# A change to a kernel

A Trainium2 kernel in Tile. Each change is traced through the code before it is run; then its result is given, and at the end why.

## The inputs

From the reference program:

~~~python
D_MODEL = 1024
BATCH = 1
SEQ = 2048
DEPTH = 1
CTX_LEN = 256
GRID_W = 64
N_MIXERS = 4
GROUP_W = D_MODEL // N_MIXERS
HEADS = 4
HEAD_V = GROUP_W // HEADS
HEAD_QK = HEAD_V // 2
N_DIR = 2
D_FF = 4 * D_MODEL
N_MOD = 6
CHUNK = 64
EPS = 1e-6
GN_EPS = 64e-5
M_INIT = -1e30
ML_SIZES = (HEADS * HEAD_QK, HEADS * HEAD_QK, GROUP_W, GROUP_W, N_DIR * HEADS, N_DIR * HEADS)
RW_DECAY_LORA = 64
RW_ICLR_LORA = 64
RW_GATE_LORA = 128
RW_DECAY_SCALE = math.exp(-0.5)
RW_SIZES = (GROUP_W, GROUP_W, GROUP_W, RW_DECAY_LORA, RW_ICLR_LORA, RW_GATE_LORA)
GLA_GATE_LORA = 16
GLA_LOGIT_NORM = 16.0
GL_SIZES = (HEADS * HEAD_QK, HEADS * HEAD_QK, GROUP_W, GLA_GATE_LORA, GROUP_W)
GD_CONV = 3
GD_SIZES = (3 * GROUP_W, GROUP_W, N_DIR * HEADS, N_DIR * HEADS)
ML_W = sum(ML_SIZES)
RW_W = sum(RW_SIZES)
GL_W = sum(GL_SIZES)
GD_W = sum(GD_SIZES)
P_IN = ML_W + RW_W + GL_W + GD_W
kernel_name = 'hybrid_mlstm_rwkv7_gla_gdn_prefix_block'
_first_inputs = setup_inputs
~~~

The reference program's inputs, by name, type and shape:

~~~text
x: float32 [1, 2048, 1024]
c: float32 [1, 1024]
ctx: float32 [1, 256, 1024]
c_ctx: float32 [1024]
ada_w: float32 [1, 1024, 6144]
ada_b: float32 [1, 6144]
norm1_w: float32 [1, 1024]
norm2_w: float32 [1, 1024]
w_in: float32 [1, 1024, 3632]
w_out: float32 [1, 1024, 1024]
ml_ig_b: float32 [1, 2, 4]
ml_fg_b: float32 [1, 2, 4]
ml_norm_w: float32 [1, 256]
rw_mu_prev: float32 [1, 1024]
rw_mu_next: float32 [1, 1024]
rw_w0: float32 [1, 2, 256]
rw_w_up: float32 [1, 2, 64, 256]
rw_a0: float32 [1, 2, 256]
rw_a_up: float32 [1, 2, 64, 256]
rw_g_up: float32 [1, 128, 256]
rw_k_k: float32 [1, 256]
rw_k_a: float32 [1, 256]
rw_r_k: float32 [1, 256]
rw_gn_w: float32 [1, 256]
rw_gn_b: float32 [1, 256]
gl_gate_up: float32 [1, 2, 16, 128]
gl_gate_b: float32 [1, 2, 128]
gl_norm_w: float32 [1, 256]
gd_conv_w: float32 [1, 3, 3, 768]
gd_a_log: float32 [1, 2, 4]
gd_dt_bias: float32 [1, 2, 4]
gd_norm_w: float32 [1, 256]
mlp_w1: float32 [1, 1024, 4096]
mlp_w2: float32 [1, 4096, 1024]
final_norm_w: float32 [1024]
~~~

## The kernel

This version passes the check below. Parts that the changes do not touch are left out, as marked.

~~~python
import collections
import math
from contextlib import ExitStack
from itertools import chain
import numpy as np
import concourse.bass as bass
import concourse.tile as tile
from concourse import mybir
F32 = mybir.dt.float32
F32R = mybir.dt.float32r
BF16 = mybir.dt.bfloat16
I32 = mybir.dt.int32
# ... lines 13 to 15 left out
PSUM = bass.MemoryType.PSUM
DRAM = bass.MemoryType.DRAM
D = 1024
L = 2304
NCTX = 256
NCH = 36
KT = 8
# ... lines 23 to 27 left out
SPAN = [(0, 4), (33, 36), (25, 33), (4, 11), (11, 19), (19, 25)]
# ... lines 29 to 33 left out
QT = (4, 5, 9, 11, 14, 16, 22)
# ... lines 35 to 38 left out
def host_constants():
# ... lines 40 to 44 left out
    for d in range(2):
        inc, st = incl[d].astype(np.float32), strict[d].astype(np.float32)
# ... lines 47 to 62 left out
PACK = [("cfm", (2, 8)), ("adabF", (48,)), ("k_ident", (128,)), ("k_headsel", (2,)), ("k_pairsel", (2,)), ("k_rm", (324,)),
# ... lines 64 to 69 left out
def host_layout(I):
    f = {k: np.asarray(v) for k, v in I.items()}
    A = {}
# ... lines 73 to 96 left out
    A["wgate"] = np.ascontiguousarray(w[:, gcol].reshape(KT, 128, 48).transpose(1, 0, 2))
# ... lines 98 to 104 left out
    cw = f["gd_conv_w"][0].reshape(9, 768)
    A["gconv"] = np.ascontiguousarray(cw.reshape(9, 6, 128).transpose(2, 1, 0))
    gb = np.zeros((128, len(CHUNKS), 4), np.float32)
    for r, (a, b) in enumerate(CHUNKS):
        for i, k in enumerate(("ml_ig_b", "ml_fg_b", "gd_a_log", "gd_dt_bias")):
# ... lines 110 to 120 stand in the diff
    A["fnw"] = _fm(f["final_norm_w"])
    A.update({"k_" + k: v for k, v in host_constants().items()})
    A["k_inc"] = np.concatenate([A.pop("k_inc0"), A.pop("k_inc1")], 1)
    A["pack"] = np.concatenate([A.pop(k).reshape(128, -1) for k, _ in PACK], 1)
    return {k: np.ascontiguousarray(v) for k, v in A.items()}
ORDER = mybir.DependencyInfo(mybir.DependencyClass.NoSync, mybir.DependencyReason.DATA)
SL = [slice(0, 64), slice(64, 128)]
C3 = "p (c t) -> p c t"
class Bank:
    def __init__(self, t):
        self.t, self.last = t, {}
class Kern:
    def __init__(self, ctx, tc, A, out):
        self.ctx, self.tc, self.nc, self.A, self.out = ctx, tc, tc.nc, A, out
        nc = self.nc
        self.V, self.S, self.G, self.T, self.DQ = nc.vector, nc.scalar, nc.gpsimd, nc.tensor, nc.sync
    def tt(self, o, a, b, op, e=None):
        return (e or self.V).tensor_tensor(out=o, in0=a, in1=b, op=op)
    def ts(self, o, a, s1, op0, s2=None, op1=None, e=None):
        if op1 is None:
            return (e or self.V).tensor_scalar(o, a, s1, None, op0)
        return (e or self.V).tensor_scalar(o, a, s1, s2, op0, op1)
    def stt(self, o, a, s, b, op0, op1):
        return self.V.scalar_tensor_tensor(o, a, s, b, op0, op1)
    def act(self, o, a, f, scale=1.0, bias=0.0, accum=None):
        if accum is not None:
            return self.S.activation(o, a, f, bias=bias, scale=scale, accum_out=accum)
        return self.S.activation(o, a, f, bias=bias, scale=scale)
    def dma(self, o, i, q=None):
        return (q or self.DQ).dma_start(out=o, in_=i)
# ... lines 151 to 154 left out
    def grp(self, t, par, mms):
        for k, (o, l, r) in enumerate(mms):
            i = self.T.matmul(o, l, r, start=k == 0, stop=k == len(mms) - 1)
            if k == 0:
                p = t.last.get(par)
                if p is not None:
                    self.tc.add_manual_dep(i.ins, p, ORDER, reason="one sum at a time in a bank")
        t.last[par] = i.ins.name
    def weave(self, t, mms):
        qs = [range(m[0].start // 32, m[0].stop // 32) for m in mms]
        left = collections.Counter(q for r in qs for q in r)
        for (rows, cols, l, r), quarters in zip(mms, qs):
            for q in quarters:
                left[q] -= 1
            prev = {t.last[q] for q in quarters if q in t.last}
            assert not prev or all(q in t.last for q in quarters)
            i = self.T.matmul(t.t[rows, cols], l, r, start=not prev, stop=not any(left[q] for q in quarters), skip_group_check=True)
            for p in prev:
                self.tc.add_manual_dep(i.ins, p, ORDER, reason="the first product of the bank's rows first")
            t.last.update({q: i.ins.name for q in quarters})
    def bank(self, pool, tag, nm, bufs=None):
        if bufs is None:
            return Bank(pool.tile([128, 512], F32, tag=tag, name=nm))
        return Bank(pool.tile([128, 512], F32, tag=tag, name=nm, bufs=bufs))
    def mm(self, o, l, r, start=True, stop=True):
        return self.T.matmul(o, l, r, start=start, stop=stop)
    def tr(self, o, i, n=128):
        b, m = i.base_partition(), i.shape[1]
        I = self.ident[b:b + n, b:b + n]
        if m < 128:
            return self.T.matmul(o, i, I, start=True, stop=True)
        return self.T.transpose(o, i, I)
    def inv_sqrt(self, o, m, t):
        self.tt(o, m, self.mhalf[:o.shape[0], :o.shape[1]], ALU.pow, e=self.G)
        self.tt(t, o, o, ALU.mult)
        self.stt(t, t, -0.5, m, ALU.mult, ALU.mult)
# ... lines 191 to 204 left out
    def consts(self):
        A, c = self.A, self.ctx.enter_context(self.tc.tile_pool(name="const", bufs=1))
        self.cp = c
        pk = c.tile([128, sum(math.prod(x) for _, x in PACK)], F32, name="pack")
# ... lines 209 to 219 left out
        self.first = v["k_first"]
# ... lines 221 to 237 left out
        self.reg = c.tile([128, 2, 2, NCH], F32, name="reg")
        self.leg = c.tile([128, 2, NCH], F32, name="leg")
        self.fs = [c.tile([128, NCH], F32, name=f"fs{d}") for d in range(2)]
    def scratch(self):
        dp = self.ctx.enter_context(self.tc.tile_pool(name="scr", bufs=1, space=DRAM))
        X = self.X = {}
        self.slot = lambda d, i: 20 + i if d else i + 6 if i < 7 else i - 7
        def mk(n, shape):
            X[n] = dp.tile(list(shape), F32, name="x_" + n)
        for r, (t0, n) in enumerate(ROUNDS):
# ... lines 248 to 252 left out
            mk(f"rows{r}", (2, nch, 2, 2, 5, 64))
            mk(f"bg{r}", (2, 4 * nch, 2, 64))
            mk(f"rbr{r}", (128, n))
# ... lines 256 to 262 stand in the diff
        mk("sN", (3, 4, 2, 8, 4160))
        mk("sX", (3, 2, 4, 2, 8, 4160))
        mk("mix", (128, NCH, 4, 2, 64))
    def fill(self):
        X = self.X
        z, one = (self.sp.tile([128, 1024], F32, tag=x, name="s_" + x, bufs=self.sb[x]) for x in ("s_b", "s_x"))
# ... lines 269 to 275 stand in the diff
        for i in range(3):
            for x in range(2):
                f = X["sX"][i, x].rearrange("u m c f -> (u m c f)")
                self.dma(f.rearrange("(p a f) -> p a f", p=128, a=4), zb)
    def silu_small(self, p, o, x, nm):
        mk = lambda k: p.tile(list(x.shape), F32, name=k + nm)
# ... lines 282 to 285 left out
        self.V.reciprocal(n, e)
        self.tt(o, x, n, ALU.mult)
    def phase0(self):
# ... lines 289 to 292 left out
        with self.tc.tile_pool(name="p0", bufs=1) as p:
            cr = p.tile([16, 128], F32, name="crow")
# ... lines 295 to 325 left out
        bufs = [self.wst.tile([128, 1024], F32, tag=t, name="adaw", bufs=self.wb) for t in ("wst", "whi", "wlo") for _ in range(2)]
# ... lines 327 to 366 left out
        return self.pp.tile([128, 260], F32, tag="c1", name=nm, bufs=5)
# ... lines 368 to 446 left out
        self.tt(wl, w, hi.bitcast(F32), ALU.subtract, e=lo)
        return hi, wl
    def dense(self, o, pairs, start=True, stop=True):
        n = len(pairs)
        first = None
        for k, (ah, al, bh, bl) in enumerate(pairs):
            m = self.mm(o, ah, bh, start and k == 0, False)
            first = first or m
# ... lines 455 to 457 left out
    def fm_tile(self, i, r=None, m=128):
# ... lines 459 to 463 left out
        both = r == 1 and i not in QT
# ... lines 465 to 471 left out
    def tm_pair(self, i, r=None):
# ... lines 473 to 481 left out
        for o in range(0, self.cols[None].stop, 256):
            b = self.bank(self.pd, "pd", "ps_z")
            for a in range(2):
                t = slice(o + 128 * a, o + 128 * a + 128)
                mms = []
# ... lines 487 to 495 left out
    def together(self, gens):
# ... lines 497 to 501 left out
        yield from gens[0]
# ... lines 503 to 506 left out
    def tm_put(self, st, dst, n):
        m = n // 2
        self.dma(dst[:2 * m].rearrange("(i c) t w -> (c t) i w", c=2), st[:, :m])
        if n % 2:
# ... lines 511 to 517 stand in the diff
        st = self.t2("tm")
        ws = self.windows(nch)
        for i, a in enumerate(ws):
            self.tr(ps[:, 128 * i:128 * i + 128], src[:, 64 * a:64 * a + 128])
        n = 128 * len(ws)
        self.act(st[:, :n], ps[:, :n], AF.Copy)
        self.tm_out(st[:, :n].rearrange("p (i r w) -> p i r w", r=2, w=64), dst[:nch, :, :, f0:f0 + 64], nch)
    def scan_add(self, o, x, m, rev):
        p, n = x.shape
        if rev:
            o, x = o[:, ::-1], x[:, ::-1]
        b0 = x.base_partition()
        w = m.shape[1]
# ... lines 531 to 533 left out
    def gates(self, parts):
        l, w = self.tokens(parts)
        self.gz = self.gp.tile([48, 512], F32, tag="gz", name="gz")
        self.act(self.gz[:, :w], self.fm_tile(None, None, 48)[:48], AF.Copy)
# ... lines 538 to 545 left out
            s = self.X[f"grow{r}"][row + 4 * d:row + 4 * d + 4, :].rearrange("h (c t) -> (h c) t", t=64)
            self.dma(t[64 * d:64 * d + n, :], s)
# ... lines 548 to 558 stand in the diff
        r, i = self.part(c)
        return self.X[f"bg{r}"][d].rearrange("(r f c) k t -> r f c k t", r=2, f=2)[par, :, i:]
    def gd_scalars(self, r):
        nch = ROUNDS[r][1] // 64
        X = self.X
# ... lines 564 to 573 left out
        rows = self.gp.tile([128, 3, 64], F32, tag="gs_rows", name="gs_rows", bufs=1)
        bg = self.gp.tile([128, 2, 64], F32, tag="gs_bg", name="gs_bg", bufs=1)
        eg = mk("eg")
# ... lines 577 to 594 left out
        tot, st = mk("tot", 4), mk("st", 4)
        for d in range(2):
            sl = SL[d]
# ... lines 598 to 610 left out
        for d in range(2):
# ... lines 612 to 615 left out
            self.col_out(r, d, 320, [eg[p], bg[p, 1], bg[p, 0]])
    def col_out(self, r, d, f0, srcs):
# ... lines 618 to 621 left out
        for k, s in enumerate(srcs):
            for p in SL:
                self.tr(ps[p, k], s, np_)
        st = self.gp.tile([128, 8, 3, 2], F32, tag="gs_cols", name="gs_cols", bufs=2)[:, :nch]
        for par, p in enumerate(SL):
            h = 2 * nch * par
# ... lines 628 to 634 stand in the diff
        cv = self.pp.tile([128, 512], F32, tag="cv", name="cv", bufs=2)
        cw = self.vec["gconv"]
        if r == 0:
# ... lines 638 to 640 left out
            self.act(cx[:, 1:257], ps, AF.Copy)
            o, th = cv[:, 0:256], cx
            for j in range(3):
                if j == 0:
                    self.ts(o, cx[:, 0:256], cw[:, ti, 3:4], ALU.mult)
                else:
                    self.stt(o, cx[:, j:j + 256], cw[:, ti, 3 + j:4 + j], o, ALU.mult, ALU.add)
            n = 256
        else:
# ... lines 650 to 656 left out
            new = img[:, n0:n0 + nn, 1:65]
# ... lines 658 to 664 left out
                self.G.tensor_copy(img[:, 0:2, 1:65], self.gcar["L"][ti].rearrange(r2, b=64))
            if "R" in HAVE[r]:
                self.G.tensor_copy(img[:, n0 + nn:n0 + nn + 2, 1:65], self.gcar["R"][ti].rearrange(r2, b=64))
# ... lines 668 to 705 left out
    def tm_tiles(self, i, chunks, dst, f0, fill, r=None):
        banks = self.tm_pair(i, r)
        st = self.t4("tm").rearrange("p (i r w) -> p i r w", r=2, w=128)
# ... lines 709 to 727 left out
    def v_tiles(self, r, i, c0):
        def fill(o, ps):
            self.act(o, ps, AF.Copy)
        yield from self.tm_tiles(i, [*range(*CHUNKS[r], 4)], self.X["tm"], c0, fill, r)
    def gd_k(self, r):
        X = self.X
        c0, c1 = SPAN[r]
        for ft in range(2):
# ... lines 736 to 740 left out
    def gd_vq(self, r):
        X = self.X
        c0, c1 = SPAN[r]
        for ft in range(2):
# ... lines 745 to 753 left out
    def rw_mix(self, r, wi, ti, own=None):
        c0, mp, mn = self.rc0[:, ti:ti + 1], self.vec["mup"][:, ti:ti + 1], self.vec["mun"][:, ti:ti + 1]
# ... lines 756 to 761 left out
        p0 = 64 if s0 > a else 1
# ... lines 763 to 769 left out
            self.G.tensor_copy(zb[:, 0:65], self.rcar["L"][ti])
        if "R" in HAVE[r]:
            self.G.tensor_copy(zb[:, n0 + nn:n0 + nn + 65], self.rcar["R"][ti])
# ... lines 773 to 780 left out
    def rw_round(self, r, *between):
        hasq = r > 0
# ... lines 783 to 791 left out
        for ft in range(2):
# ... lines 793 to 810 left out
    def rw_group(self, r, ft, c0, c1, k, kk, wa, rr, v, gl):
        X = self.X
        hasq = r > 0
        nc_ = c1 - c0
# ... lines 815 to 821 left out
        for d in range(2):
# ... lines 823 to 856 left out
            ke = self.t2("ke").rearrange("p (a c t) -> p a c t", a=2, t=64)[:, :, :nc_]
            self.tt(ke.rearrange("p a c t -> p c a t"), f4[:, :, 0:2, :], end.unsqueeze(3).to_broadcast([128, nc_, 2, 64]), ALU.mult)
            pt = self.psum("ps_ke").rearrange("p (i r x w) -> p i r x w", r=2, x=2, w=64)
            for i, b in enumerate(ws):
                for x in range(2):
                    self.tr(pt[:, i, :, x], ke[:, x, b:b + 2].rearrange("p c t -> p (c t)"))
            st = self.t2("st").rearrange("p (i r x w) -> p i r x w", r=2, x=2, w=64)
            flat = "p i r x w -> p (i r x w)"
            self.act(st[:, :len(ws)].rearrange(flat), pt[:, :len(ws)].rearrange(flat), AF.Copy)
            o = self.td[d] + 128 * ft
            self.tm_out(st.rearrange("p i r x w -> p i r (x w)"), X["tm"][c0:c1, :, :, o:o + 128], nc_)
        pv = self.psum("ps_v").rearrange("p (w i d) -> p w i d", w=2, d=128)
        vt = self.t1("vt")[:, :256].rearrange("p (i d) -> p i d", d=128)
        fs = slice(128 * ft, 128 * ft + 128)
        for i, b in enumerate(ws):
            t = slice(a0 + 64 * b, a0 + 64 * b + 128)
            self.tr(pv[:, 0, i], v[:, t])
            if hasq:
# ... lines 875 to 881 stand in the diff
        self.stt(kts[0], rr[:, a0:a0 + n], self.vec["rrk"][:, ft:ft + 1], kts[0], ALU.mult, ALU.mult)
        pb = self.psum("ps_bon")
        for i, b in enumerate(ws):
            self.mm(pb[:, 2 * i:2 * i + 2], kts[0][:, 64 * b:64 * b + 128], self.headsel)
        bo = self.small(4, "bon")
        self.V.tensor_copy(bo, pb[:, 0:4])
        bo = bo.rearrange("p (i r) -> p i r", r=2).unsqueeze(3).to_broadcast([128, 2, 2, 64])
        g = pv[:, 1]
        gw, gb = (self.rgn[:, x, ft:ft + 1].to_broadcast([128, 2, 128]) for x in range(2))
        s2 = self.t2("s2").rearrange("p (i r x d) -> p i r x d", r=2, x=2, d=64)
        s0, s1 = s2[:, :, :, 0], s2[:, :, :, 1]
        self.tt(s0, r4(g), r4(gw), ALU.mult)
        self.tt(s1, r4(vt), bo, ALU.mult, e=self.G)
        self.tt(s1, s1, r4(gb), ALU.add, e=self.G)
        self.tt(s1, s1, r4(g), ALU.mult)
        self.tm_out(s2.rearrange("p i r x d -> p i r (x d)"), X["gat"][c0:c1, :, :, 896 + 128 * ft:1024 + 128 * ft], nc_)
    def ml_round(self, r):
        X = self.X
        t0, n = ROUNDS[r]
        cs = slice(t0 // 64, (t0 + n) // 64)
        nc_ = n // 64
        if r:
            q = self.t4("mq").rearrange("p (c x t) -> p c x t", x=2, t=64)[:, :nc_]
# ... lines 905 to 907 left out
            self.dma(X["fm"][:, cs, 17:19].rearrange("p c x t -> p c (x t)"), q.rearrange("p c x t -> p c (x t)"))
            yield
        k = self.t2("mk")[:, :n]
        self.act(k, self.fm_tile(17, r), AF.Copy)
        if r:
# ... lines 913 to 919 stand in the diff
        bias = self.vec["gbias"][:, r]
        ig, fg, e, b, m = (self.gtile(x) for x in ("x", "bl", "u", "a", "s2"))
# ... lines 922 to 928 left out
        self.stt(fg, fg, 0.0, e, ALU.min, ALU.subtract)
        for d in range(2):
            self.scan_add(b[SL[d]], fg[SL[d]], self.rm64, d == 1)
        self.tt(fg, fg, self.first, ALU.add)
# ... lines 933 to 943 left out
    def ml_final(self, d, r):
        X = self.X
        t0, n = ROUNDS[r]
        nch = n // 64
        c0 = t0 // 64
# ... lines 949 to 974 left out
        re = self.gp.tile([32, 2, 64], F32, tag="mf_re", name="mf_re", bufs=1)[:np_]
# ... lines 976 to 988 left out
    def gl_round(self, r):
        X = self.X
        t0, n = ROUNDS[r]
        cs = slice(t0 // 64, (t0 + n) // 64)
        nc_ = n // 64
# ... lines 994 to 1003 left out
        for d in range(2):
# ... lines 1005 to 1027 left out
            for h in range(0, nc_, 4):
                w = min(4, nc_ - h)
                y = self.t4("lq2").rearrange("p (c i x t) -> p c i x t", i=2, x=2, t=64)[:, :w]
                for i, u in enumerate((x, G)):
                    for p_ in range(2):
                        self.stt(y[:, :, i, p_], c3(u)[:, h:h + w], self.pairsel[:, p_:p_ + 1], c3(q)[:, h:h + w],
                                 ALU.mult, ALU.mult)
                for i, o in enumerate((self.slot(d, 4), self.slot(d, 11))):
                    self.dma(X["fm"][:, t0 // 64 + h:t0 // 64 + h + w, o:o + 2].rearrange("p c a t -> p c (a t)"),
                             y[:, :, i].rearrange("p c x t -> p c (x t)"))
            self.act(e, e, AF.Exp, scale=-1 / 16.0)
# ... lines 1039 to 1045 stand in the diff
        self.wst, self.hp, self.pd = pool("wst", bufs=1), pool("hp", bufs=1), pool("pd", bufs=2, space=PSUM)
        self.mcar, self.memo, self.pairs, self.kept = {}, {}, {}, []
        self.wi, self.wb, self.b2 = 0, 2, 7
        self.side = iter(())
    def phase_pools(self, es, n, lb, pb, *more):
        def pool(k, **kw):
            return es.enter_context(self.tc.tile_pool(name=n + k, reuse_waits="tile", **kw))
# ... lines 1053 to 1069 left out
    def round_(self, i, rw_done):
# ... lines 1071 to 1076 left out
        def first(r):
# ... lines 1078 to 1081 left out
        yield from self.together([first(r) for r in parts])
        rw_done()
        yield from self.together([chain(self.ml_round(r), self.gl_round(r)) for r in parts])
# ... lines 1085 to 1094 left out
    def solve(self, units, tags, fe):
        X, R = self.X, range
# ... lines 1097 to 1101 left out
        def find():
# ... lines 1103 to 1105 left out
            v3 = lambda t: t[:np_].rearrange("p (j i) -> p j i", i=32)
# ... lines 1107 to 1111 left out
            for j in R(31):
                ni, nc_ = 31 - j, j + 1
# ... lines 1114 to 1125 left out
    def solve_prep(self, d, c0, sN, A, B):
        X, R = self.X, range
# ... lines 1128 to 1130 left out
        for x, o in ((0, self.slot(d, 1)), (2, self.slot(d, 8))):
            self.dma(ab[:, :, x:x + 2].rearrange("p c a t -> p c (a t)"), X["fm"][:, c0:c0 + 2, o:o + 2].rearrange("p c a t -> p c (a t)"))
        self.dma(gk.rearrange("p c f t -> p c (f t)"), X["fm"][:, c0:c0 + 2, 13:15].rearrange("p c f t -> p c (f t)"))
        gr = B[:, 0:512].rearrange("p (f c k t) -> p f c k t", c=2, k=2, f=2)
        for par in R(2):
            two = any(a <= c0 < b - 1 for a, b in CHUNKS)
            for c in ([slice(0, 2)] if two else [slice(0, 1), slice(1, 2)]):
                n = c.stop - c.start
                i = self.bg_of(c0 + c.start, d, par)[:, 0:n].rearrange("f c k t -> f (c k t)").unsqueeze(0)
# ... lines 1140 to 1146 stand in the diff
        for c in R(2):
            for f in R(2):
                for p in SL:
                    lr = (ab[p, c, x] for x in ((f, 2 + f) if d == 0 else (2 + f, f)))
                    self.mm(ps[p, 0, c, f], *lr)
                for p in SL:
                    self.mm(ps[p, 1, c, f], gk[p, c, f], gk[p, c, f])
        self.act(nt[:, 0], ps[:, 0], AF.Copy, scale=-1.0)
        bc = [128, 2, 2, 64]
        col = lambda k: gc[:, :, k].unsqueeze(3).to_broadcast(bc)
# ... lines 1157 to 1163 left out
        for par in R(2):
            self.dma(sN[par, :, :4096].rearrange("c (j i) -> j c i", i=64), n3[SL[par]])
    def solve_post(self, d, c0, sN, sD, sT, A, B):
        X, R = self.X, range
        v = lambda t: t[:, :4096].rearrange("c (j i) -> j c i", i=64)
        T = A[:, 0:512].rearrange("p (c i) -> p c i", i=64)
        st, sx = (sT, sD) if d == 0 else (sD, sT)
# ... lines 1171 to 1179 stand in the diff
        p1, p2 = ps[:, 0], ps[:, 1]
        lh = [(up(par, 0), up(par, 1)) for par in R(2)]
        for c in R(8):
            for lo, hi in lh:
                self.mm(p1[hi, c], nb[lo, c], xb[lo, c] if d == 0 else T[lo, c, h[0]])
        for lo, hi in lh:
            self.act(z[hi], p1[hi], AF.Copy)
        for c in R(8):
            for lo, hi in lh:
                if d == 0:
                    self.mm(p2[lo, c], z[hi, c], T[hi, c, h[1]])
                else:
                    self.mm(p2[hi, c], xb[hi, c], z[hi, c])
        for lo, hi in lh:
# ... lines 1194 to 1197 left out
    def scan_pools(self):
# ... lines 1199 to 1201 left out
        self.kp, self.wp = pool("kp", bufs=1), pool("wp", bufs=1)
# ... lines 1203 to 1210 left out
        for d in range(2):
            bufs = []
            for i in range(2):
                t = self.kp.tile([128, 2, 64], F32, name=f"glS{d}{i}")
                self.G.memset(t, 0.0)
                bufs.append(t)
            self.glS.append(bufs)
            t = self.state[d] = self.state_tile()
            self.G.memset(t, 0.0)
# ... lines 1220 to 1226 stand in the diff
        return self.wp.tile([128] + shape, F32, tag=nm, name=nm, bufs=bufs or 2)
    def by_half(self, t, src):
        for h, p in enumerate(SL):
            self.dma(t[p], src[:, h])
    def group(self, d, c0):
        X, R, sl = self.X, range, SL
        assert (d, c0 // 2) in self.solved and all((d, r) in self.finals for r, (a, n) in enumerate(ROUNDS) if a <= 64 * c0 < a + n)
# ... lines 1234 to 1257 stand in the diff
        for h, p in enumerate(sl):
            self.dma(rw[p].rearrange("p f k t -> p (f k t)"), i[h:h + 1].to_broadcast([64, 640]))
# ... lines 1260 to 1269 stand in the diff
        f2, g2 = sl, [slice(128, 192), slice(192, 256)]
        s3 = "p (f d) -> p f d"
        gv, gk, mk = tms[:, 0:128], tms[:, 128:256], tms[:, 256:320]
        re, lk = tmd[:, 0:256].rearrange("p (f x d) -> p f x d", x=2, f=2), tmd[:, 256:320]
        gc, mc = (tmd[:, x:x + 6].rearrange("p (k f) -> p k f", k=3) for x in (320, 326))
        gr = lambda k: rw[:, :, k]
        cr = lambda ft: slice(128 + 64 * ft, 192 + 64 * ft)
        cl = lambda ft: slice(256 + 64 * ft, 320 + 64 * ft)
        cm = lambda ft: slice(384 + 65 * ft, 449 + 65 * ft)
        b = self.bank(self.qa, "att", "ps_att", 1).t
        rk = b[:, 0:256].rearrange("p (a t) -> p a t", t=64)
        ra, pk = (b[:, x:x + 128].rearrange("p (f t) -> p f t", f=2) for x in (256, 384))
# ... lines 1282 to 1300 stand in the diff
        bc = lambda t, k, w=64: t[:, k].unsqueeze(2).to_broadcast([128, 2, w])
        v3 = lambda t: t.rearrange(s3, f=2)
        ng = self.neg[d].unsqueeze(1).to_broadcast([128, 2, 64])
        if hasq:
            ga = self.wt("ga", [2, 64])
# ... lines 1306 to 1322 stand in the diff
        self.tt(v3(mke), v3(mk), bc(mc, 1, 32), ALU.mult)
        if hasq:
            md = self.wt("md", [2, 64])
            self.tt(md, gr(1), bc(mc, 0), ALU.subtract)
            self.tt(md, md, ng, ALU.add)
# ... lines 1328 to 1343 stand in the diff
                    self.mm(ps[p0:p0 + 32, :, i0:i1], ka[sl[par], 6, 32 * jh:32 * jh + 32], ka[sl[par], 4:6, i0:i1])
            def keep(p, hh):
                m = self.inc[d][p, hh].unsqueeze(1).to_broadcast([p.stop - p.start, 2, 32])
                self.V.copy_predicated(lS[p, :, hh], m, ps[p, :, hh])
# ... lines 1348 to 1399 stand in the diff
        if second:
            gat = self.lt("gat", [GC, 1152])
            self.by_half(gat[:, 0], X["gat"][c0])
# ... lines 1403 to 1418 stand in the diff
                self.act(dn, b.t[:, 0:130:129], AF.Abs)
                self.tt(dn, dn, mc[:, 2], ALU.max)
                self.V.reciprocal(dn, dn)
                self.tt(y, v3(b.t[:, 1:129]), dn.unsqueeze(2).to_broadcast([128, 2, 64]), ALU.mult)
                if second:
                    self.tt(y, y, v3(yp[:, 0, 0]), ALU.add, e=self.G)
            else:
# ... lines 1426 to 1428 left out
                else:
                    self.act(y, b.t[:, 0:384], AF.Copy)
# ... lines 1431 to 1452 left out
        self.V.reduce_sum(s1, yr, axis=AX.X)
        self.stt(yr, s1.unsqueeze(3).to_broadcast([128, GC, 2, 64]), -1.0 / 64, yr, ALU.mult, ALU.add)
        self.act(sq, y, AF.Square)
        self.V.reduce_sum(ss, sq, axis=AX.X)
# ... lines 1457 to 1469 left out
    def tails(self, blocks):
        A, X, R = self.A, self.X, range
# ... lines 1472 to 1476 left out
        def up(f0, h, fin=iter(())):
# ... lines 1478 to 1494 left out
        def down(f0, aa, x1, qs=R(4), rms=None):
            for q in qs:
                w = self.load_w(A["w2"][f0 // FG, q], 128, self.G if q % 2 else None)
                ps = [ps5("ps_a") for _ in R(2)]
                for x, i in ((0, R(3)), (1, R(2)), (0, R(3, 4)), (1, R(2, 4))):
                    m = self.dense(ps[x], [(w[0][:, 2 * k + x], w[1][:, 2 * k + x]) + aa[k] for k in i], i[0] == 0, i[-1] == FG - 1)
                    if rms and q == 3 and x == 1 and i[0] == 0:
                        self.tc.add_manual_dep(m.ins, rms, ORDER, reason="the next block's norm first")
# ... lines 1503 to 1516 left out
        prev = None
        fin = iter(())
        for parts in blocks:
# ... lines 1520 to 1529 left out
            for m in R(4):
# ... lines 1531 to 1540 left out
                for x in R(2):
                    nw = self.vec["nw"][:, m, x:x + 1]
# ... lines 1543 to 1569 left out
            prev = tok, aa, x1
        yield from down(32 - FG, *prev[1:])
        yield from final(prev[0], prev[2])
def interleave(gen, queue, steps, n, lo=0.0, hi=1.0, extra=()):
# ... lines 1574 to 1588 left out
def body(ctx, tc, A, out):
# ... lines 1590 to 1618 left out
    with ExitStack() as both:
        K.sp = both.enter_context(tc.tile_pool(name="sp", bufs=1))
        with ExitStack() as es:
# ... lines 1622 to 1645 left out
            def r4():
                finals((F, 5), (B, 5), (B, 4))
                solves([(B, 24), (F, 18), (B, 22), (F, 20)], [(B, 20), (F, 22), (B, 18), (F, 24)], [(B, 6), (B, 4)], beside=True)
                finals((F, 2), (F, 1), (B, 3))
# ... lines 1650 to 1664 left out
    A = {n: nc.dram_tensor(n, a.shape, mybir.dt.from_np(a.dtype), kind="ExternalInput").ap() for n, a in arrays.items()}
# ... lines 1666 to 1671 left out
~~~

## The check

Each version is built for the chip and then run in the instruction-level simulator with its race detector on. The run must end, and the outputs must be finite and agree with the reference within bounds. A version can fail by a data race, a semaphore race, a deadlock, NaN or inf, wrong values, a read of memory that it has not written, or a refusal by the build. The simulator fills memory that was never written with NaN and refuses most reads of bytes that still belong to an earlier tile. Tile gives a tile its slot at its first write; tiles of one tag take their slots in the order in which the code first writes them, while other ready work may be reordered; a deadlock over slots is found when the kernel is built.

## Change 1, to the kernel above

~~~diff
--- before.py
+++ after.py
@@ -110,11 +110,11 @@
             for d in range(2):
                 gb[64 * d:64 * d + 4 * (b - a), r, i] = np.repeat(f[k][0][d][[0, 2, 1, 3]], b - a)
     A["gbias"] = gb
-    A["nw"] = np.stack([f[k][0].reshape(2, 2, 64)[:, ::-1].transpose(0, 2, 1).reshape(128, 2)
+    A["nw"] = np.stack([f[k][0].reshape(2, 2, 64).transpose(0, 2, 1).reshape(128, 2)
                         for k in ("ml_norm_w", "gl_norm_w", "gd_norm_w")], 1)
     A["ggup"] = np.ascontiguousarray(f["gl_gate_up"][0][:, :, p32].transpose(1, 0, 2))
     A["ggb"] = np.ascontiguousarray(f["gl_gate_b"][0][:, p32].T)
-    wo = f["w_out"][0].reshape(4, 2, 2, 64, 1024)[[0, 2, 3, 1]][:, :, ::-1].transpose(0, 2, 1, 3, 4).reshape(KT, 128, 1024)
+    wo = f["w_out"][0].reshape(4, 2, 2, 64, 1024)[[0, 2, 3, 1]].transpose(0, 2, 1, 3, 4).reshape(KT, 128, 1024)
     A["wout"] = np.ascontiguousarray(wo.reshape(KT, 128, 8, 128).transpose(2, 1, 0, 3))
     A["w1"] = np.ascontiguousarray(f["mlp_w1"][0].reshape(KT, 128, 32, 128).transpose(2, 1, 0, 3))
     A["w2"] = np.ascontiguousarray(f["mlp_w2"][0].reshape(8, 4, 128, 4, 2, 128).transpose(0, 3, 2, 1, 4, 5).reshape(8, 4, 128, 8, 128))
@@ -256,7 +256,7 @@
         mk("sc", (16, 128))
         mk("m_fs", (2, 4, NCH))
         mk("tm", (NCH, 64, 2, 1370))
-        self.td = 386, 1038
+        self.td = 0, 1038
         mk("gat", (NCH, 64, 2, 1152))
         mk("fm", (128, NCH, 33, 64))
         mk("t64", (2, 18, 128, 512))
@@ -269,7 +269,7 @@
         self.G.memset(z[:, :520], 0.0)
         self.G.memset(one[:, :NCH], 1.0)
         for ft in range(2):
-            c = 256 + 129 * ft
+            c = 588 + 129 * ft
             for par, p in enumerate(SL):
                 self.dma(X["tm"][:, :, par, c:c + 1].rearrange("c t o -> t c o"), one[p, :NCH].unsqueeze(2))
         zb = z[:, :520].unsqueeze(1).to_broadcast([128, 4, 520])
@@ -511,7 +511,7 @@
             self.dma(dst[n - 1], st[SL[1], m])
     def tm_out(self, st, dst, n):
         for par in range(2):
-            self.tm_put(st[:, :, par], dst[:, :, 1 - par], n)
+            self.tm_put(st[:, :, par], dst[:, :, par], n)
     def to_tm(self, src, dst, f0):
         nch = src.shape[1] // 64
         ps = self.psum("ps_tm")
@@ -548,11 +548,7 @@
     def row_out(self, r, d, k0, t, p0):
         n, k1 = ROUNDS[r][1] // 32, k0 + t.shape[1]
         o = self.X[f"rows{r}"][d]
-        if k0 < 2:
-            for par in range(2):
-                self.dma(o[:, 1 - par, :, k0].rearrange("c f t -> f c t"), t[p0 + n * par:p0 + n * par + n, 0])
-        else:
-            self.dma(o[:, :, :, k0:k1].rearrange("c h f k t -> (h f) c (k t)"), t[p0:p0 + 2 * n].rearrange("p k t -> p (k t)"))
+        self.dma(o[:, :, :, k0:k1].rearrange("c h f k t -> (h f) c (k t)"), t[p0:p0 + 2 * n].rearrange("p k t -> p (k t)"))
     def part(self, c):
         return next((r, c - a) for r, (a, b) in enumerate(CHUNKS) if a <= c < b)
     def bg_of(self, c, d, par):
@@ -628,7 +624,7 @@
             self.act(st[p], ps[p, :, h:h + 2 * nch].rearrange("p k (f c) -> p c k f", f=2), AF.Copy)
         for par, p in enumerate(SL):
             f = self.td[d] + f0
-            o = self.X["tm"][a:b, :, 1 - par, f:f + 6].rearrange("c t w -> t c w")
+            o = self.X["tm"][a:b, :, par, f:f + 6].rearrange("c t w -> t c w")
             self.dma(o, st[p].rearrange("p c k f -> p c (k f)"))
     def gd_conv(self, r, wi, ti):
         ps = self.fm_tile(wi, r)
@@ -875,7 +871,7 @@
                 self.mm(pv[:, 1, i], gl[:, t], self.rgup[:, fs])
         self.act(vt, pv[:, 0], AF.Copy)
         r4 = lambda t: t.rearrange("p i (r d) -> p i r d", r=2)
-        self.tm_out(r4(vt), X["tm"][c0:c1, :, :, 64 * ft:64 * ft + 64], nc_)
+        self.tm_out(r4(vt), X["tm"][c0:c1, :, :, 332 + 64 * ft:396 + 64 * ft], nc_)
         if not hasq:
             return
         self.tt(kts[0], kts[0], kts[1], ALU.add)
@@ -913,7 +909,7 @@
             self.dma(X["fm"][:, cs, 19], k.rearrange(C3, t=64))
         self.to_tm(k, X["tm"][t0 // 64:], 974)
         yield
-        yield from self.v_tiles(r, 18, 257)
+        yield from self.v_tiles(r, 18, 589)
     def ml_scalars(self, r):
         X = self.X
         np_ = ROUNDS[r][1] // 16
@@ -1039,7 +1035,7 @@
             self.tt(e, e, k, ALU.mult)
             self.dma(X["fm"][:, cs, self.slot(d, 6)], c3(e))
             yield
-        yield from self.v_tiles(r, 24, 128)
+        yield from self.v_tiles(r, 24, 460)
     def common_pools(self):
         def pool(n, **kw):
             return self.ctx.enter_context(self.tc.tile_pool(name=n, **kw))
@@ -1140,7 +1136,7 @@
                 self.dma(gr[SL[par], :, c].rearrange("p f c k t -> p f (c k t)"), i.to_broadcast([64, 2, 128 * n]))
         gc = self.sp.tile([128, 12], F32, tag="gc", name="gc", bufs=2).rearrange("p (c k f) -> p c k f", c=2, k=3)
         for par in R(2):
-            self.dma(gc[SL[par]].rearrange("p c k f -> p c (k f)"), X["tm"][c0:c0 + 2, :, 1 - par, self.td[d] + 320:self.td[d] + 326].rearrange("c t w -> t c w"))
+            self.dma(gc[SL[par]].rearrange("p c k f -> p c (k f)"), X["tm"][c0:c0 + 2, :, par, self.td[d] + 320:self.td[d] + 326].rearrange("c t w -> t c w"))
         row = lambda k: gr[:, :, :, k].rearrange("p f c t -> p c f t")
         nt = B[:, 512:1024].rearrange("p (m c f t) -> p m c f t", m=2, c=2, f=2)
         ps = self.bank(self.qa, "yy", "ps_n", 1).t.rearrange("p (m c f t) -> p m c f t", m=2, c=2, f=2)
@@ -1171,9 +1167,9 @@
         xb, nb = (A[:, x:x + 256].rearrange("p (c i) -> p c i", i=32) for x in (512, 768))
         z = B[:, :256].rearrange("p (c i) -> p c i", i=32)
         h = [slice(0, 32), slice(32, 64)]
-        up = lambda par, x: slice(64 * (1 - par) + 32 * x, 64 * (1 - par) + 32 * x + 32)
+        up = lambda par, x: slice(64 * par + 32 * x, 64 * par + 32 * x + 32)
         for par in R(2):
-            self.dma(T[SL[1 - par]], v(st[par]))
+            self.dma(T[SL[par]], v(st[par]))
             self.dma(xb[up(par, d)], v(sx[par])[h[d], :, h[d]])
             self.dma(nb[up(par, 0)], v(sN[par])[h[0], :, h[1]])
         ps = self.bank(self.qa, "yy", "ps_s", 1).t.rearrange("p (x c i) -> p x c i", x=2, i=32)
@@ -1220,7 +1216,7 @@
         self.met, self.done, self.solved = set(), set(), set()
         self.finals = set()
     def state_tile(self):
-        return self.wp.tile([128, 2, 514], F32, tag="St", name="St", bufs=4)
+        return self.wp.tile([128, 514], F32, tag="St", name="St", bufs=4)
     def lt(self, nm, shape, bufs=None):
         return self.lp.tile([128] + shape, F32, tag=nm, name=nm, bufs=bufs or self.lb.get(nm, self.lb.get("", 2)))
     def wt(self, nm, shape, bufs=None):
@@ -1234,24 +1230,15 @@
         s = self.ngr[d]
         self.ngr[d] += 1
         hasq = c0 >= 4
-        other = sl[::-1]
         st = self.state[d]
-        L = self.lt("L", [2, 10, 64])
-        lo, w = (0, 6) if hasq else (1, 2)
-        for par in R(2):
-            o = self.slot(d, 7 + lo)
-            self.dma(L[sl[par], par, lo:lo + w], X["fm"][sl[par], c0, o:o + w])
-        for par in R(2):
-            self.dma(st[other[par], par, 128:514], X["tm"][c0, :, 1 - par, 0:386])
-        kc = self.lt("kc", [14, 64])
-        ka, cfm = (kc[:, 7:14], kc[:, 0:7]) if d else (kc[:, 0:7], kc[:, 7:14])
+        fm = self.lt("fm", [20, 64])
+        ff, ka, cfm = (fm[:, x:x + n] for x, n in (((14, 6), (7, 7), (0, 7)) if d else ((0, 6), (6, 7), (13, 7))))
         if hasq:
-            o = 13 if d else 6
-            self.dma(kc, X["fm"][:, c0, o:o + 14])
+            o = 13 if d else 0
+            self.dma(fm, X["fm"][:, c0, o:o + 20])
         else:
-            o = self.slot(d, 0)
-            self.dma(ka[:, :4], X["fm"][:, c0, o:o + 4])
-            self.dma(cfm[:, :2], X["fm"][:, c0, 13:15])
+            for t, o in ((ff[:, 1:3], self.slot(d, 8)), (ka[:, :4], self.slot(d, 0)), (cfm[:, :2], 13)):
+                self.dma(t, X["fm"][:, c0, o:o + t.shape[1]])
         rw = self.lt("rw", [2, 5, 64])
         r, i = self.part(c0)
         i = X[f"rows{r}"][d, i].rearrange("h f k t -> h (f k t)")
@@ -1260,10 +1247,11 @@
         X64 = self.lt("t64", [2, 2, 64])
         i = X["t64"][d, c0 // 2].rearrange("p (m c w) -> p m c w", m=2, c=2)
         self.dma(X64.rearrange("p m f t -> p m (f t)"), i[:, :, c0 % 2])
-        tm = self.lt("tm", [652])
-        o = 718 if d else 386
-        self.by_half(tm, X["tm"][c0, :, :, o:o + 652])
-        tms, tmd = (tm[:, 0:320], tm[:, 320:652]) if d else (tm[:, 332:652], tm[:, 0:332])
+        tm = self.lt("tm", [1038])
+        o = 332 if d else 0
+        self.by_half(tm, X["tm"][c0, :, :, o:o + 1038])
+        vs, tms, tmd = (tm[:, x:y] for x, y in (((0, 386), (386, 706), (706, 1038)) if d else ((332, 718), (718, 1038), (0, 332))))
+        Lt, Lq = self.lt("Lt", [8, 64]), self.lt("Lq", [4, 64])
         second = c0 in self.met
         if hasq:
             self.met.add(c0)
@@ -1282,19 +1270,16 @@
         lo, w = (0, 2) if hasq else (1, 1)
         for ft in R(2):
             x, n = (2 * ft, 2) if hasq else (1 + ft, 1)
-            both = [(p, q, L[p, par]) for par, (p, q) in enumerate(zip(sl, other))]
-            for p, q, l in both:
-                self.mm(rk[q, x:x + n], ka[p, 3 * ft], l[:, x:x + n])
+            for p in sl:
+                self.mm(rk[p, x:x + n], ka[p, 3 * ft], ff[p, x:x + n])
             if hasq:
-                for p, q, l in both:
-                    self.mm(ra[q, ft], ka[p, 1 + ft], l[:, 3 * ft])
-                for p, q, l in both:
-                    self.mm(pk[q, ft], cfm[p, ft], cfm[p, 2 + ft])
+                for p in sl:
+                    self.mm(ra[p, ft], ka[p, 1 + ft], ff[p, 3 * ft])
+                for p in sl:
+                    self.mm(pk[p, ft], cfm[p, ft], cfm[p, 2 + ft])
         m3 = self.rwm[d].rearrange("p (a t) -> p a t", t=64)
         x = slice(0, 4) if hasq else slice(1, 3)
-        for par in R(2):
-            q = other[par]
-            self.tt(L[q, par, x], rk[q, x], m3[q, x], ALU.mult)
+        self.tt(Lt[:, x], rk[:, x], m3[:, x], ALU.mult)
         if hasq:
             ara = self.wt("ara", [2, 64])
             self.tt(ara, ra, m3[:, 0:1].to_broadcast([128, 2, 64]), ALU.mult)
@@ -1306,17 +1291,12 @@
             self.tt(ga, gr(0), bc(gc, 1), ALU.subtract)
             self.tt(ga, ga, ng, ALU.add)
             self.act(ga, ga, AF.Exp)
-            for par in R(2):
-                q = other[par]
-                self.tt(L[q, par, 6:8], ga[q], pk[q], ALU.mult)
+            self.tt(Lt[:, 4:6], ga, pk, ALU.mult)
         kw = self.wt("kw", [2, 64])
         self.tt(kw, cfm[:, 0:2], gr(2), ALU.mult)
         if hasq:
-            for par in R(2):
-                p = sl[par]
-                k2 = "p (k f) t -> p k f t"
-                self.tt(L[p, par, 6:10].rearrange(k2, k=2), cfm[p, 2:6].rearrange(k2, k=2), rw[p, :, 3:5].rearrange("p f k t -> p k f t"),
-                        ALU.mult)
+            k2 = "p (k f) t -> p k f t"
+            self.tt(Lq.rearrange(k2, k=2), cfm[:, 2:6].rearrange(k2, k=2), rw[:, :, 3:5].rearrange("p f k t -> p k f t"), ALU.mult)
         vb, ke, mke = self.wt("vb", [128]), self.wt("ke", [128]), self.wt("mke", [64])
         self.tt(v3(vb), v3(gv), bc(gc, 2), ALU.mult)
         self.tt(v3(ke), v3(gk), bc(gc, 0), ALU.mult)
@@ -1328,16 +1308,14 @@
             self.act(md, md, AF.Exp)
             b = self.bank(self.qa, "att", "ps_ml", 1).t
             pm, ps = (b[:, x:x + 128].rearrange("p (f t) -> p f t", f=2) for x in (0, 128))
-            for par in R(2):
-                self.mm(pm[other[par]], cfm[sl[par], 6], cfm[sl[par], 4:6])
-            for par in R(2):
-                q = other[par]
-                self.tt(L[q, par, 8:10], md[q], pm[q], ALU.mult)
+            for p in sl:
+                self.mm(pm[p], cfm[p, 6], cfm[p, 4:6])
+            self.tt(Lt[:, 6:8], md, pm, ALU.mult)
             lS = self.glS[d][s % 2]
             h = [slice(0, 32), slice(32, 64)]
             for jh in R(2):
                 for par in R(2):
-                    p0 = 64 * (1 - par) + 32 * jh
+                    p0 = 64 * par + 32 * jh
                     full = jh == d
                     i0 = 0 if full else 32 * jh
                     i1 = 64 if full else 32 * jh + 32
@@ -1348,52 +1326,41 @@
             keep(slice(0, 128), h[1 - d])
             for par in R(2):
                 keep(slice(64 * par + 32 * d, 64 * par + 32 * d + 32), h[d])
-            for par in R(2):
-                q = other[par]
-                self.G.tensor_copy(L[q, par, 4:6], lS[q])
         def chb(nm):
             return self.bank(self.qa, "ch", nm, 1)
         b = chb("ps_R")
-        fp = [(ft, par, sl[par], other[par]) for ft in R(2) for par in R(2)]
-        self.weave(b, [(q, f2[ft], L[:, par, 1 + ft], st[:, par, cr(ft)]) for ft, par, p, q in fp]
-                   + [(q, g2[ft], kw[p, ft], st[p, par, f2[ft]]) for ft, par, p, q in fp])
+        fp = [(ft, p) for ft in R(2) for p in sl]
+        vr, vl, vm = (lambda ft, c=c: vs[:, c(ft).start - 128:c(ft).stop - 128] for c in (cr, cl, cm))
+        self.weave(b, [(p, f2[ft], Lt[p, 1 + ft], vr(ft)[p]) for ft, p in fp]
+                   + [(p, f2[ft], ff[p, 1 + ft], st[p, cr(ft)]) for ft, p in fp]
+                   + [(p, g2[ft], kw[p, ft], st[p, f2[ft]]) for ft, p in fp])
         rR, gR = self.wt("rR", [128]), self.wt("gR", [128])
         self.act(rR, b.t[:, 0:128], AF.Copy)
         self.tt(gR, vb, b.t[:, 128:256], ALU.add)
         b = chb("ps_U")
         for m, o, r in ((0, f2, rR), (1, g2, gR)):
-            for ft, par, p, q in fp:
-                self.mm(b.t[q, o[ft]], X64[q, m, ft], r[q, f2[ft]])
-        U = self.wt("U", [128])
-        self.act(U, b.t[:, 0:128], AF.Copy)
-        for par in R(2):
-            q = other[par]
-            self.V.tensor_copy(st[q, par, 0:128], b.t[q, 128:256])
+            for ft, p in fp:
+                self.mm(b.t[p, o[ft]], X64[p, m, ft], r[p, f2[ft]])
+        U = self.wt("U", [256])
+        self.act(U, b.t[:, 0:256], AF.Copy)
         b = chb("ps_S")
-        q = lambda par, ft: slice(64 * par + 32 * ft, 64 * par + 32 * ft + 32)
         fh = lambda ft: slice(32 * ft, 32 * ft + 32)
         mms = []
-        for x, w, k, c in ((256, 65, mke, cm), (321, 64, lk, cl)):
-            mms += [(q(par, ft), slice(x, x + w), k[t, fh(ft)], st[t, par, c(ft)]) for ft, par, p, t in fp]
-        mms += [(p, f2[ft], ke[t, f2[ft]], st[t, par, f2[ft]]) for ft, par, p, t in fp]
-        mms += [(p, cr(ft), re[t, ft, ft], st[t, par, cr(ft)]) for ft, par, p, t in fp]
-        mms += [(p, cr(ft), re[t, ft, 1 - ft], U[t, f2[ft]]) for ft, par, p, t in fp]
+        for x, w, k, v in ((256, 65, mke, vm), (321, 64, lk, vl)):
+            mms += [(slice(p.start + 32 * ft, p.start + 32 * ft + 32), slice(x, x + w), k[p, fh(ft)], v(ft)[p]) for ft, p in fp]
+        mms += [(p, cr(ft), re[p, ft, ft], vr(ft)[p]) for ft, p in fp]
+        mms += [(p, f2[ft], ke[p, f2[ft]], U[p, g2[ft]]) for ft, p in fp]
+        mms += [(p, cr(ft), re[p, ft, 1 - ft], U[p, f2[ft]]) for ft, p in fp]
         self.weave(b, mms)
         new = self.state[d] = self.state_tile()
         e = 0 if d else 63
-        for par in R(2):
-            p = sl[par]
-            for x, eg in ((0, rw[p, :, 3, e:e + 1]), (128, self.reg[p, d, :, c0:c0 + 1])):
-                y = slice(x, x + 128)
-                self.tt(v3(new[p, par, y]), v3(st[p, par, y]), eg.to_broadcast([64, 2, 64]), ALU.mult, e=self.G)
-        for par in R(2):
-            p = sl[par]
-            o = new[p, par, 0:256]
-            self.tt(o, o, b.t[p, 0:256], ALU.add)
-            for x, y, w, f in ((384, 256, 65, self.fs[d]), (256, 321, 64, self.leg[:, d])):
-                tw = lambda t: t.unsqueeze(1).to_broadcast([64, 2, w])
-                self.stt(new[p, par, x:x + 2 * w].rearrange(s3, f=2), tw(st[p, par, x:x + w]), f[p, c0:c0 + 1], tw(b.t[p, y:y + w]),
-                         ALU.mult, ALU.add)
+        for x, eg in ((0, rw[:, :, 3, e:e + 1]), (128, self.reg[:, d, :, c0:c0 + 1])):
+            y = slice(x, x + 128)
+            self.tt(v3(new[:, y]), v3(st[:, y]), eg.to_broadcast([128, 2, 64]), ALU.mult, e=self.G)
+        self.tt(new[:, 0:256], new[:, 0:256], b.t[:, 0:256], ALU.add)
+        for x, y, w, f in ((384, 256, 65, self.fs[d]), (256, 321, 64, self.leg[:, d])):
+            tw = lambda t: t.unsqueeze(1).to_broadcast([128, 2, w])
+            self.stt(new[:, x:x + 2 * w].rearrange(s3, f=2), tw(st[:, x:x + w]), f[:, c0:c0 + 1], tw(b.t[:, y:y + w]), ALU.mult, ALU.add)
         if not hasq:
             return
         yall = self.lt("yall", [GC, 4, 128])
@@ -1403,16 +1370,19 @@
             yp, gat = gat[:, :, 0:512].rearrange("p c (m f) -> p c m f", m=4), gat[:, :, 512:]
         for ms in ("m", "lgr"):
             b = self.bank(self.qa, "yy", "ps_y" + ms, 1)
-            first, then = [], []
+            first, then, last = [], [], []
             for mi, mm in enumerate(ms):
                 w = 65 if mm == "m" else 64
-                for ft, par, p, q in fp:
+                for ft, p in fp:
                     y = slice(128 * mi + w * ft, 128 * mi + w * ft + w)
-                    x, c = {"m": (8 + ft, cm(ft)), "l": (4 + ft, cl(ft)), "g": (6 + ft, f2[ft]), "r": (3 * ft, cr(ft))}[mm]
-                    first.append((q, y, L[:, par, x], st[:, par, c]))
+                    f, c, t, v = {"m": (Lq[:, 2 + ft], cm(ft), Lt[:, 6 + ft], vm(ft)), "l": (ff[:, 4 + ft], cl(ft), lS[:, ft], vl(ft)),
+                                  "g": (Lq[:, ft], f2[ft], Lt[:, 4 + ft], U[:, g2[ft]]),
+                                  "r": (ff[:, 3 * ft], cr(ft), Lt[:, 3 * ft], vr(ft))}[mm]
+                    first.append((p, y, f[p], st[p, c]))
+                    then.append((p, y, t[p], v[p]))
                     if mm == "r":
-                        then.append((q, y, ara[q, ft], U[q, f2[ft]]))
-            self.weave(b, first + then)
+                        last.append((p, y, ara[p, ft], U[p, f2[ft]]))
+            self.weave(b, first + then + last)
             if ms == "m":
                 y = v3(yall[:, 0, 0])
                 dn = self.wt("dn", [2])
~~~

### Trace

**Step 1. Hunks in order.**
- `host_layout`: the `[:, ::-1]` head flip leaves `nw` and `wo`.
- `scratch`: `self.td` goes from `386, 1038` to `0, 1038`. `fill`: ones columns start at 588 instead of 256.
- `tm_out`, `col_out`, and `solve_prep`'s `gc`: half `par` replaces `1 - par`.
- `row_out`: the branch for `k0 < 2` goes.
- Value writers to `X["tm"]`: 0→332, 257→589, 128→460.
- `solve_post`: `up` and `T` use half `par`.
- `state_tile`: [128,2,514]→[128,514].
- `group`: tiles `L`, `kc` become `fm`, `Lt`, `Lq`; `tm` is 1038 wide; `U` is 256 wide. Each K=128 product becomes two K=64 products, and outputs land on the head's own half.

**Step 2. Is the new column map of `X["tm"]` consistent?** With `td[0]=0`, direction 0 owns 0..331: `re` 0:256, `lk` 256:320, columns at 320 and 326. Values: rw 332:460 (ft=0 at 332, ft=1 at 396), gla at 460:588, ml at 589:717, ones at 588 and 588+129=717. The shared part 718:1038 is unchanged (`to_tm(..., 974)` fills the last 64), and direction 1 owns 1038:1370.

Reads: d=0 loads 0:1038 and splits (332,718), (718,1038), (0,332). d=1 loads 332:1370 and splits (0,386), (386,706), (706,1038), which are columns 332:718, 718:1038 and 1038:1370. These agree. `vr(0)` is `vs[:, 0:64]`, `vl(0)` is `vs[:, 128:192]` = 460, `vm(0)` is `vs[:, 256:321]` = 588..652 and `vm(1)` is 653..717. The ones sit in column 0 of head 0 and column 64 of head 1, so outputs 0 and 129 are the sums that `b.t[:, 0:130:129]` takes. The contents read per group (values, shared part, the direction's own part) are the old ones, at the columns their writers now fill, so no newly unwritten column is read.

**Step 3. Feature slots.** `slot(0,i)` is i+6 for i<7 and i-7 otherwise; `slot(1,i)` is 20+i. For d=0, `fm` loads 0..19: `ff` at 0..5 is i=7..12, `ka` at 6..12 is i=0..6, `cfm` is 13..19. For d=1 it loads 13..32: `cfm` 0..6, `ka` 7..13 is 20..26, `ff` 14..19 is 27..32, which is the last of 33. Without queries, `ff[:,1:3]` comes from `slot(d,8)`, `ka[:, :4]` from `slot(d,0)`, and `cfm[:, :2]` from 13. The uses there are `ff[p,1+ft]`, `ka[p,0]`, `ka[p,3]` and `cfm[:,0:2]`, all written.

**Step 4. Is every half flip removed on both sides?** Before, outputs stood on `other[par]`; now they stand on `sl[par]`. `row_out` for k 0 and 1 fed `gr(0)` and `gr(1)`, used on the output half; it now writes `h` = par like k≥2. `col_out` writes `par`; `by_half` puts half h on `SL[h]`, and `solve_prep` reads `par`. `tm_out` covers the keys, values and gates shown. `solve_post` puts `T` on `SL[par]`, with `xb`, `nb`, `z` on `up(par, x)`, and `X64[p]` meets `r[p]`.

On the host, head 2a+b has a on rows and b as tile index: `wo` transposes (m,a,b,d) to (m,b,a,d), and `nw` puts b last. With half b now holding head b, dropping the reversal of axis b in both is what is required.

**Step 5. Does `row_out` get a legal width for k0<2?** The old branch took `t[..., 0]`; the new one writes `k0:k0 + t.shape[1]`. If a caller passed two rows at k0=1, row 2 would be overwritten. The calls are left out, so this cannot be settled from the printed lines; nothing printed shows such a width. The pattern `(h f) c (k t)` has mergeable h and f, with 4·nch source rows (2n, n=2·nch).

**Step 6. PSUM order and row tiles.** In `ps_R`, `fp` gives (0,SL0), (0,SL1), (1,SL0), (1,SL1). The first product of each half finds no `prev`, so `start=True`; the other columns come with `start=False` onto cleared bits and overwrite; in the `f2` columns `ff`×state is then added. Every product to rows 0..63 also contracts rows 0..63 in the lists that `group` gives to `weave`, so none of those lists puts two row tiles into one bank and quadrant. The Trainium skill, on the PSUM page, confines a `first_mm` clear to the bank and written quadrants.

In `ps_S`, the first four outputs are rows 0:32, 64:96, 32:64 and 96:128, each starting its own quadrant. The later 64-row products find both quarters in `t.last`, so the assertion holds. The last `yy` list entry is (SL1, ft=1) in `last`, after all of `first` and `then`; its start is false.

**Step 7. Product by product against the old contraction.**
- Recurrent value: old `L[:,par,1+ft]` × `st` is `Lt[p,1+ft]`×`vr` plus `ff[p,1+ft]`×`st`.
- g: `Lq[:,ft]`×`st[f2]` plus `Lt[:,4+ft]`×`U[g2]`.
- m: `Lq[:,2+ft]`×`st[cm]` plus `Lt[:,6+ft]`×`vm`.
- l: `ff[:,4+ft]` with state, `lS[:,ft]` with `vl`.
- r: indices 0 and 3, plus `ara`×`U[f2]`.

`U` copies all of 0:256 from `ps_U`, whose two m passes write f2 and g2 on both halves. `Lt[:,0:4]`, 4:6 and 6:8 are written before these reads; `lS` is zeroed in `scan_pools` and then filled by `keep`.

**Step 8. State coverage.** `new` gets 0:256 from two GpSimd products and one VectorE add, 384:514 and 256:384 from `stt`. That is all 514 columns on 128 partitions. The first state is a whole `memset`. GpSimd touches only SBUF (`rw`, `reg`, `st`); each VectorE instruction takes one PSUM tensor. The broadcasts [128,2,1]→[128,2,64] match.

**Step 9. Is `lS` overwritten while products read it?** Its copy into `L` is gone, so matmuls now read `glS[d][s % 2]`. Group s+2 writes it again by `copy_predicated`; both accesses name the same tile, so Tile orders the write after the reads.

**Step 10. Space and slots.** Per buffer, `L`+`kc`+`tm` was 5120+3584+2608=11312 bytes; `fm`+`tm`+`Lt`+`Lq` is 5120+4152+2048+1024=12344. `St` falls from 16448 to 8224 bytes, and `U` grows 1024 over two buffers. At two buffers, the total falls. `Lq` is requested without queries yet never written then; it takes no slot, as a slot is given at first write. `St` still has 4 buffers with one new tile per group.

**Step 11. Weighing.** No printed line yields a fault. The largest exposure is the omitted `row_out` callers, and after it any omitted writer to `tm` with its own half index. The riskiest new access is the direct 1038-column load, closed by `vs, tms, tmd = ...` matching the writers at 332, 460, 588/589 and `td`. The forecast is that the version passes.

Verdict before the run: it passes the check (chance of passing: 88 in 100).

### Result

The version passed the check. It also gave the right result on a Trainium2 chip.

## Why change 1 passed

A near version failed with a data race:

~~~text
PsumBankConflict: PSUM bank conflict (core 0): PE WRITE(ps_R_4882) and the earlier PE WRITE(ps_R_4882) both use PSUM bank 2, partitions 64-95, and nothing orders them: the earlier instruction is PE instruction #1506 and engine PE is only synchronized with PE instructions through #1495. PSUM collision: two Tensor Engine matmuls from different row tiles (stationary operands at SBUF partitions 0 and 64, tiling mode 64x64) write the same PSUM bank quadrant (partitions 64-127 and 64-127) without ordering. The PE array runs different row tiles of one tiling mode concurrently; on trn2 this is NRT error 1004 (PSUM_COLLISION) at 4 or more fp32 columns per matmul and silently wrong sums at 1-2 columns [cut]
~~~

From that version to this one (the hunks that bear on the fault; 11 others are left out):

~~~diff
--- before.py
+++ after.py
@@ -125,5 +125,4 @@
     return {k: np.ascontiguousarray(v) for k, v in A.items()}
 ORDER = mybir.DependencyInfo(mybir.DependencyClass.NoSync, mybir.DependencyReason.DATA)
-AFTER = mybir.DependencyInfo(mybir.DependencyClass.Sync, mybir.DependencyReason.DATA)
 SL = [slice(0, 64), slice(64, 128)]
 C3 = "p (c t) -> p c t"
@@ -171,8 +170,7 @@
             assert not prev or all(q in t.last for q in quarters)
             i = self.T.matmul(t.t[rows, cols], l, r, start=not prev, stop=not any(left[q] for q in quarters), skip_group_check=True)
-            k = l.base_partition()
-            for p, pk in prev:
-                self.tc.add_manual_dep(i.ins, p, ORDER if k == pk else AFTER, reason="the first product of the bank's rows first")
-            t.last.update({q: (i.ins.name, k) for q in quarters})
+            for p in prev:
+                self.tc.add_manual_dep(i.ins, p, ORDER, reason="the first product of the bank's rows first")
+            t.last.update({q: i.ins.name for q in quarters})
     def bank(self, pool, tag, nm, bufs=None):
         if bufs is None:
@@ -1338,9 +1330,9 @@
             return self.bank(self.qa, "ch", nm, 1)
         b = chb("ps_R")
-        fp = [(ft, par, sl[par], other[par]) for ft in R(2) for par in R(2)]
+        fp = [(ft, p) for ft in R(2) for p in sl]
         vr, vl, vm = (lambda ft, c=c: vs[:, c(ft).start - 128:c(ft).stop - 128] for c in (cr, cl, cm))
-        self.weave(b, [(q, f2[ft], ff[p, 1 + ft], st[p, cr(ft)]) for ft, par, p, q in fp]
-                   + [(q, g2[ft], kw[p, ft], st[p, f2[ft]]) for ft, par, p, q in fp]
-                   + [(q, f2[ft], Lt[q, 1 + ft], vr(ft)[q]) for ft, par, p, q in fp])
+        self.weave(b, [(p, f2[ft], Lt[p, 1 + ft], vr(ft)[p]) for ft, p in fp]
+                   + [(p, f2[ft], ff[p, 1 + ft], st[p, cr(ft)]) for ft, p in fp]
+                   + [(p, g2[ft], kw[p, ft], st[p, f2[ft]]) for ft, p in fp])
         rR, gR = self.wt("rR", [128]), self.wt("gR", [128])
         self.act(rR, b.t[:, 0:128], AF.Copy)
@@ -1383,13 +1374,13 @@
             for mi, mm in enumerate(ms):
                 w = 65 if mm == "m" else 64
-                for ft, par, p, q in fp:
+                for ft, p in fp:
                     y = slice(128 * mi + w * ft, 128 * mi + w * ft + w)
                     f, c, t, v = {"m": (Lq[:, 2 + ft], cm(ft), Lt[:, 6 + ft], vm(ft)), "l": (ff[:, 4 + ft], cl(ft), lS[:, ft], vl(ft)),
                                   "g": (Lq[:, ft], f2[ft], Lt[:, 4 + ft], U[:, g2[ft]]),
                                   "r": (ff[:, 3 * ft], cr(ft), Lt[:, 3 * ft], vr(ft))}[mm]
-                    first.append((q, y, f[p], st[p, c]))
-                    then.append((q, y, t[q], v[q]))
+                    first.append((p, y, f[p], st[p, c]))
+                    then.append((p, y, t[p], v[p]))
                     if mm == "r":
-                        last.append((q, y, ara[q, ft], U[q, f2[ft]]))
+                        last.append((p, y, ara[p, ft], U[p, f2[ft]]))
             self.weave(b, first + then + last)
             if ms == "m":
~~~

The change splits each stacked K=128 product into two K=64 products that add into one bank. It would break most easily if the halves had their stationary operands in different row tiles.

In the near version they did. Its `ps_R` list put `ff[p, 1 + ft]` and `kw[p, ft]` into rows `q`, the opposite half, and then `Lt[q, 1 + ft]` into the same `q`. Rows 64-127 thus got stationary operands at partitions 0 and 64, the two that the message names. The pair is likely an `Lt` product and an earlier `ff` or `kw` one. `weave` asked for `AFTER` where the base changed, yet the message says PE was synchronized only through #1495. Why that edge gave no wait is not printed.

Here `fp = [(ft, p) for ft in R(2) for p in sl]`, and every `ps_R` and `yy` entry takes output, stationary and moving rows from the same `p`. Each half of a bank sees one row tile, so plain `ORDER` suffices. That different row tiles may not write one bank together is the PSUM page's rule; the message applies it per quadrant. In the kernel before the change, `L[:, par, 1 + ft]` held both parts in one 128-row operand.

The trace in hindsight. Step 6 decided it: "Every product to rows 0..63 also contracts rows 0..63", which is exactly what the near version lacked.

Step 6 has one false sentence: "The last `yy` list entry is (SL1, ft=1) in `last`". This holds for `lgr` only. For `ms == "m"`, `last` stays empty and the final entry is in `then`; its start is still false.

The other numbers recount: columns 332, 460, 588 and 717, and 11312 against 12344 bytes. Step 11 ranks the 1038-column load as the riskiest access; the near run points to the row tiles instead.

Step 5 left the `row_out` callers open, and step 4's host head order rested on left-out parts of `tails`. The pass and the correct chip result settle both for this version.

To carry over. When a 128-row contraction is split into 64-row products that accumulate in one PSUM bank, check that all products into a given quadrant have stationary operands in the same row tile. Do not count on a dependency between two Tensor Engine matmuls to separate different row tiles unless a wait is seen.
